# A change to a kernel

A Trainium2 kernel in Tile for eight cores. Each change is traced through the code before it is run; then its result is given, and at the end why.

## The inputs

From the reference program:

~~~python
D_MODEL = 2048
BATCH = 1
SEQ = 512
DEPTH = 2
N_EVEN = (DEPTH + 1) // 2
N_ODD = DEPTH // 2
W_A = D_MODEL // 2
W_B = D_MODEL // 2
HEAD_DIM = 64
CONV_A = 3
CONV_B = 31
W_C = D_MODEL
POOL_WINDOWS = (2, 4, 8, 16)
N_POOL_GROUPS = len(POOL_WINDOWS)
G_C = W_C // N_POOL_GROUPS
EVEN_IN = 4 * W_A + 3 * W_B
ODD_IN = 2 * W_C
EPS = 1e-6
kernel_name = "hybrid_shortconv_conformer_pool_sandwich"
_drawn_inputs = setup_float32
def setup_float32(seed: int = 0) -> dict:
    key = jax.random.key(0)
    ks = jax.random.split(key, 24)
    f32 = jnp.float32
    def nrm(k, shape, scale):
        return jax.random.normal(k, shape, f32) * scale
    def gain(k, shape):
        return 1.0 + 0.05 * jax.random.normal(k, shape, f32)
    return {
        "x": jax.random.normal(ks[0], (BATCH, SEQ, D_MODEL), f32),
        "e_norm_pre": gain(ks[1], (N_EVEN, D_MODEL)),
        "e_norm_post": gain(ks[2], (N_EVEN, D_MODEL)),
        "e_w_in": nrm(ks[3], (N_EVEN, D_MODEL, EVEN_IN), D_MODEL ** -0.5),
        "e_a_conv": nrm(ks[4], (N_EVEN, CONV_A, W_A), CONV_A ** -0.5),
        "e_b_conv": nrm(ks[5], (N_EVEN, CONV_B, W_B), CONV_B ** -0.5),
        "e_b_conv_bias": nrm(ks[6], (N_EVEN, W_B), 0.02),
        "e_b_ln_g": gain(ks[7], (N_EVEN, W_B)),
        "e_b_ln_b": nrm(ks[8], (N_EVEN, W_B), 0.02),
        "e_w_out": nrm(ks[9], (N_EVEN, W_A + W_B, D_MODEL), (W_A + W_B) ** -0.5),
        "o_norm_pre": gain(ks[10], (N_ODD, D_MODEL)),
        "o_norm_post": gain(ks[11], (N_ODD, D_MODEL)),
        "o_w_in": nrm(ks[12], (N_ODD, D_MODEL, ODD_IN), D_MODEL ** -0.5),
        "o_c_w": nrm(ks[13], (N_ODD, N_POOL_GROUPS, G_C, G_C), G_C ** -0.5),
        "o_c_b": nrm(ks[14], (N_ODD, N_POOL_GROUPS, G_C), 0.02),
        "o_c_scale": gain(ks[15], (N_ODD, W_C)),
        "o_w_out": nrm(ks[16], (N_ODD, W_C, D_MODEL), W_C ** -0.5),
    }
def setup_float32(seed=0):
    import zlib
    import numpy as np
    out = dict(_drawn_inputs(seed))
    spreads = {}
    factors = {'e_b_conv_bias': 3.101, 'e_b_ln_b': 6.75}
    for name, (base, spread) in spreads.items():
        noise = np.random.default_rng([zlib.crc32(name.encode()), seed]).standard_normal(out[name].shape)
        drawn = base * np.exp(spread * noise) if base else spread * noise
        out[name] = __import__('jax').numpy.asarray(drawn.astype(out[name].dtype))
    for name, factor in factors.items():
        out[name] = (out[name] * factor).astype(out[name].dtype)
    return out
def setup_inputs():
    return {k: jnp.asarray(v).astype(jnp.bfloat16) for k, v in setup_float32(0).items()}
~~~

## The kernel

This version passes the check below. Lines that stand in the diff are not repeated here, as marked.

~~~python
# ... lines 1 to 6 stand in the diff
ALL = ("core_a", "core_b", "hbm")
EPS = 1e-6
D = 2048
WB = 1024
def input_shard_spec():
    return {
        "e_norm_post": (None, ALL),
        "e_a_conv": (None, None, ALL),
        "e_b_conv": (None, None, ALL),
        "e_b_conv_bias": (None, ALL),
        "e_b_ln_g": (None, ALL),
        "e_b_ln_b": (None, ALL),
        "e_w_out": (None, None, ALL),
        "o_norm_pre": (None, ALL),
        "o_norm_post": (None, ALL),
        "o_c_w": (None, ("core_a", "core_b"), None, "hbm"),
        "o_c_b": (None, ("core_a", "core_b"), "hbm"),
# ... lines 24 to 29 stand in the diff
    f32 = mybir.dt.float32
    i32 = mybir.dt.int32
# ... lines 32 to 38 stand in the diff
    with (
        tc.tile_pool(name="sb", bufs=1) as P,
        tc.tile_pool(name="wk", bufs=2) as W,
        tc.tile_pool(name="pacc", bufs=4, space=PSUM) as PA,
        tc.tile_pool(name="ptr", bufs=2, space=PSUM) as PT,
        tc.tile_pool(name="pms", bufs=2, space=PSUM) as PM,
    ):
        xt = P.tile([64, 2048], bf, name="xt")
        hT = [P.tile([128, 8, 16, 32], bf, name=f"hT{h}") for h in range(2)]
        w0 = [P.tile([128, 16, 128], bf, name=f"w0_{b}") for b in range(7)]
        wo0 = P.tile([128, 16, 256], bf, name="wo0")
        w1 = [P.tile([128, 16, 256], bf, name=f"w1_{b}") for b in range(2)]
        cw = P.tile([128, 4, 256], bf, name="cw")
        wo1 = P.tile([128, 16, 256], bf, name="wo1")
        xo = P.tile([128, 4, 256], bf, name="xo")
        gp0 = P.tile([128, 256], bf, name="gp0")
        gp1 = P.tile([128, 256], bf, name="gp1")
        g0r = P.tile([16, 128], bf, name="g0r")
# ... lines 57 to 69 stand in the diff
        xv = x[0].rearrange("(t p) d -> p t d", p=128)
        wv = ins["e_w_in"][0].rearrange("(k p) (b n) -> p k b n", p=128, b=7)
        AX_, AB_, AC_, AZ_, BV_, BG_, BZ_ = range(7)
        dma = nc.sync.dma_start
        dma(out=xt[0:32], in_=x[0][bass.ds(pid * 32, 32), :])
        dma(out=xt[32:64], in_=x[0][bass.ds(pid * 32 + 256, 32), :])
        dma(out=g0r[:], in_=ins["e_norm_pre"][0].rearrange("(k p) -> k p", p=128))
        def load_w0(b, k0, k1):
            return dma(out=w0[b][:, k0:k1], in_=wv[:, k0:k1, b, bass.ds(pid * 128, 128)])
        load_w0(BG_, 0, 8)
        load_w0(BG_, 8, 16)
        held = [load_w0(BV_, 0, 8)]
        rows = {}
        nrow = 0
        nc.vector.memset(prm[:], 0.0)
        for name, ap in (
            ("bconv", ins["e_b_conv"][0]),
            ("bbias", ins["e_b_conv_bias"][:, :]),
            ("aconv", ins["e_a_conv"][0]),
            ("lng", ins["e_b_ln_g"][:, :]),
            ("lnb", ins["e_b_ln_b"][:, :]),
            ("g1", ins["o_norm_pre"][0].rearrange("(k p) -> k p", p=128)),
            ("cb", ins["o_c_b"][0, 0].rearrange("(k p) -> k p", p=128)),
            ("cs", ins["o_c_scale"][0].rearrange("(k p) -> k p", p=128)),
        ):
            n = ap.shape[0]
            rows[name] = nrow
            dma(out=prm[nrow : nrow + n, :], in_=ap)
# ... lines 98 to 104 stand in the diff
        dma(out=gp1[:], in_=ins["o_norm_post"][0].partition_broadcast(128))
        wo0v = ins["e_w_out"][0].rearrange("(k p) n -> p k n", p=128)
        w1v = ins["o_w_in"][0].rearrange("(k p) (b n) -> p k b n", p=128, b=2)
        wo1v = ins["o_w_out"][0].rearrange("(k p) n -> p k n", p=128)
        for k0 in (8, 0):
            paced.append(dma(out=wo0[:, k0 : k0 + 8], in_=wo0v[:, k0 : k0 + 8]))
        for b in range(2):
            for k0 in (0, 8):
# ... lines 113 to 119 stand in the diff
            after(paced[i], paced[i - 2])
        ident = P.tile([128, 128], bf, name="ident")
        ones = P.tile([128, 128], bf, name="ones")
        mhalf = P.tile([128, 2], f32, name="mhalf")
        nc.vector.memset(ones[:], 1.0)
        nc.vector.memset(mhalf[:], -0.5)
        nc.gpsimd.affine_select(
# ... lines 127 to 150 stand in the diff
        hx = [P.tile([128, 16, 32], bf, name=f"hx{h}") for h in range(2)]
        def xnorm():
            pp = PM.tile([128, 512], f32, name="pm")
            nc.tensor.matmul(pp[:, 0:16], lhsT=g0r[:], rhs=ident[0:16, 0:16], start=True, stop=True)
            nc.vector.tensor_copy(g0c[:], pp[:, 0:16])
            ss = P.tile([64, 2], f32, name="ss")
            junk = P.tile([64, 2, 1024], bf, name="junk")
            nc.scalar.activation(junk[:, 0], xt[:, 0:1024], AF.Square, scale=D ** -0.5, accum_out=ss[:, 0:1])
            nc.vector.tensor_tensor_reduce(
                out=junk[:, 1], in0=xt[:, 1024:2048], in1=xt[:, 1024:2048], op0=ALU.mult, op1=ALU.add,
                scale=1.0 / D, scalar=0.0, accum_out=ss[:, 1:2],
            )
            ms = P.tile([64, 1], f32, name="ms")
            nc.vector.scalar_tensor_tensor(
                out=ms[:], in0=ss[:, 0:1], scalar=EPS, in1=ss[:, 1:2], op0=ALU.add, op1=ALU.add
            )
            r = P.tile([64, 1], f32, name="r0")
            pw(r[:], ms[:])
            dr = P.tile([64, 64], bf, name="dr")
            nc.vector.tensor_scalar(out=dr[:], in0=ident[0:64, 0:64], scalar1=r[:, 0:1], scalar2=None, op0=ALU.mult)
            ps = [PT.tile([128, 8, 64], f32, name="pT") for _ in range(2)]
            for k in range(16):
                nc.tensor.matmul(
                    ps[k // 8][:, k % 8], lhsT=xt[:, k * 128 : k * 128 + 128], rhs=dr[:], start=True, stop=True
                )
            for h in range(2):
                for i in range(2):
                    last = nc.vector.tensor_tensor(
                        out=hx[h][:, 8 * i : 8 * i + 8], in0=ps[i][:, :, 32 * h : 32 * h + 32],
                        in1=g0c[:, 8 * i : 8 * i + 8].unsqueeze(2).to_broadcast([128, 8, 32]), op=ALU.mult,
                    )
                cc.remote_dma_broadcast_einops(
                    hT[h][:].rearrange("p r k t -> p r (k t)"), hx[h][:].rearrange("p k t -> p (k t)"),
                    remote_sem=sem(), repeat="R p f -> S p R f",
                )
                cc.wait_inc(S[-1], 16, acquire=[hT[h][:]])
            after(gate, last)
        pc = P.tile([128, 64], f32, name="pc")
        def params():
            pp = PM.tile([128, 512], f32, name="pm")
            nc.tensor.matmul(pp[:, 0:64], lhsT=prm[:], rhs=ident[0:64, 0:64], start=True, stop=True)
            nc.scalar.copy(pc[:], pp[:, 0:64])
        def col(name, i=0):
            c = rows[name] + i
            return pc[:, c : c + 1]
        dgB = [P.tile([128, 128], bf, name=f"dgB{j}") for j in range(31)]
        dgA = [P.tile([128, 128], bf, name=f"dgA{j}") for j in range(3)]
        def diags():
            for j in range(31):
                nc.vector.tensor_scalar(
                    out=dgB[j][:], in0=ident[:], scalar1=col("bconv", j), scalar2=0.5, op0=ALU.mult, op1=ALU.mult
                )
            for j in range(3):
                nc.vector.tensor_scalar(
                    out=dgA[j][:], in0=ident[:], scalar1=col("aconv", j), scalar2=None, op0=ALU.mult
                )
        yst = [P.tile([128, 4], f32, name=f"yst{q}") for q in range(4)]
        def xstat():
            for q in range(4):
                jk = W.tile([128, 256], bf, name="jk")
                nc.scalar.activation(jk[:], xo[:, q], AF.Square, scale=D ** -0.5, accum_out=yst[q][:, 3:4])
        glu = P.tile([128, 30 + 512], bf, name="glu")
# ... lines 213 to 225 stand in the diff
        def convB(h):
            ps = PA.tile([128, 512], f32, name="acc")
            for j in range(31):
                nc.tensor.matmul(
                    ps[:, 0:256], lhsT=dgB[j][:], rhs=glu[:, 256 * h + j : 256 * h + j + 256],
                    start=(j == 0), stop=(j == 30),
                )
            sq = P.tile([128, 256], bf, name="sq", bufs=2)
            nc.scalar.activation(cbt[h][:], ps[:, 0:256], AF.Identity, bias=col("bbias"))
            nc.scalar.activation(sq[:], ps[:, 0:256], AF.Square, bias=col("bbias"))
            return sq
        def lnstat(h, sq):
            pst = PM.tile([128, 512], f32, name="pm")
            for tt in range(2):
                sl = slice(tt * 128, tt * 128 + 128)
                nc.tensor.matmul(pst[:, tt : tt + 1], lhsT=cbt[h][:, sl], rhs=ones[:, 0:1], start=True, stop=True)
# ... lines 242 to 249 stand in the diff
            nc.vector.tensor_reduce(out=dst, in_=src.rearrange("p r f -> p f r"), axis=AX.X, op=ALU.add)
        def lnscal(h):
            sm = W.tile([128, 4], f32, name="lsm")
            sum8(sm[:], lnr[h][:])
            mu = W.tile([128, 2], f32, name="lmu")
            nc.vector.tensor_scalar(out=mu[:], in0=sm[:, 0:2], scalar1=1.0 / WB, scalar2=None, op0=ALU.mult)
            ex = W.tile([128, 2], f32, name="lex")
            nc.vector.tensor_scalar(
                out=ex[:], in0=sm[:, 2:4], scalar1=1.0 / WB, scalar2=EPS, op0=ALU.mult, op1=ALU.add
            )
            m2 = W.tile([128, 2], f32, name="lm2")
            nc.vector.tensor_tensor(out=m2[:], in0=mu[:], in1=mu[:], op=ALU.mult)
            var = W.tile([128, 2], f32, name="lvar")
            nc.vector.tensor_tensor(out=var[:], in0=ex[:], in1=m2[:], op=ALU.subtract)
            nc.vector.tensor_scalar(out=var[:], in0=var[:], scalar1=EPS, scalar2=None, op0=ALU.max)
            a = W.tile([128, 2], f32, name="la")
            pw(a[:], var[:])
            b = W.tile([128, 2], f32, name="lb")
            nc.vector.scalar_tensor_tensor(
                out=b[:], in0=mu[:], scalar=-1.0, in1=a[:], op0=ALU.mult, op1=ALU.mult
            )
            dg = P.tile([128, 2, 2, 128], bf, name="ldg", bufs=2)
            for tt in range(2):
                for i, s in enumerate((a, b)):
                    nc.vector.tensor_scalar(
                        out=dg[:, i, tt], in0=ident[:], scalar1=s[:, tt : tt + 1], scalar2=None, op0=ALU.mult
                    )
            return dg
        def lnapply(h, dg, sbz):
            pb = PM.tile([128, 512], f32, name="pm")
            for i in range(2):
                nc.tensor.matmul(
                    pb[:, i * 256 : i * 256 + 256], lhsT=ones[:], rhs=dg[:, i].rearrange("p t f -> p (t f)"),
                    start=True, stop=True,
                )
            t1 = P.tile([128, 256], f32, name="lt1", bufs=2)
            nc.vector.tensor_tensor(out=t1[:], in0=cbt[h][:], in1=pb[:, 0:256], op=ALU.mult)
            nc.vector.tensor_tensor(out=t1[:], in0=t1[:], in1=pb[:, 256:512], op=ALU.add)
            sy = P.tile([128, 256], bf, name="lsy", bufs=2)
            nc.scalar.activation(sy[:], t1[:], AF.Silu, scale=col("lng"), bias=col("lnb"))
            ub = P.tile([128, 256], bf, name="ub", bufs=2)
            nc.vector.tensor_tensor(out=ub[:], in0=sy[:], in1=sbz[:], op=ALU.mult)
            cc.remote_dma_broadcast_einops(uB[h][:], ub[:], remote_sem=sem(), repeat="R p f -> S p R f")
            cc.wait_inc(S[-1], 16, acquire=[uB[h][:]])
        def mm0(h, b):
            ps = PA.tile([128, 512], f32, name="acc")
            for k in range(16):
                nc.tensor.matmul(
                    ps[:, 0:256].rearrange("p (r t) -> p r t", r=8), lhsT=w0[b][:, k], rhs=hT[h][:, :, k],
                    start=(k == 0), stop=(k == 15),
                )
            return ps
        def silu_of(ps, name):
            t = P.tile([128, 256], bf, name=name, bufs=2)
            nc.scalar.activation(t[:], ps[:, 0:256], AF.Silu)
            return t
        saz = {}
        axs = {}
        def ax(h):
            ps = mm0(h, AX_)
            axs[h] = P.tile([128, 256], bf, name="axs", bufs=2)
            nc.scalar.copy(axs[h][:], ps[:, 0:256])
        def ac(h):
            ps = mm0(h, AC_)
            nc.vector.tensor_tensor(
                out=acx[:, 2 + 256 * h : 258 + 256 * h], in0=ps[:, 0:256], in1=axs[h][:], op=ALU.mult
# ... lines 316 to 354 stand in the diff
                scale=2.0 / D, scalar=0.0, accum_out=st[:, 1:2],
            )
            jk3 = W.tile([128, 256], bf, name="jk3")
            nc.scalar.activation(jk3[:], yg[:], AF.Square, scale=D ** -0.5, accum_out=st[:, 2:3])
# ... lines 359 to 376 stand in the diff
            )
            b = W.tile([128, 1], f32, name="yb")
            nc.vector.scalar_tensor_tensor(
# ... lines 380 to 477 stand in the diff
                )
            jk = W.tile([128, 256], bf, name="jk")
            nc.scalar.activation(jk[:], ps[:, 0:256], AF.Square, scale=D ** -0.5, accum_out=st[:, 0:1])
# ... lines 481 to 562 stand in the diff
~~~

## The check

Each version is built for the chip and then run in the instruction-level simulator with its race detector on. The run must end, and the outputs must be finite and agree with the reference within bounds. A version can fail by a data race, a semaphore race, a deadlock, NaN or inf, wrong values, a read of memory that it has not written, or a refusal by the build. The simulator fills memory that was never written with NaN and refuses most reads of bytes that still belong to an earlier tile. Tile gives a tile its slot at its first write; tiles of one tag take their slots in the order in which the code first writes them, while other ready work may be reordered; a deadlock over slots is found when the kernel is built.

## Change 1, to the kernel above

~~~diff
--- before.py
+++ after.py
@@ -1,6 +1,10 @@
 import contextlib
+import ml_dtypes
+import numpy as np
 from concourse import mybir
 import concourse.bass as bass
+from concourse.libnrt import PhysicalAddress
+from concourse.replica_groups import get_dma_mask_from_physical, logical_to_physical_core_id
 AF = mybir.ActivationFunctionType
 ALU = mybir.AluOpType
 AX = mybir.AxisListType
@@ -24,6 +28,16 @@
         "o_c_scale": (None, ALL),
         "o_w_out": (None, None, ALL),
     }
+def pool_bands():
+    i, o = np.arange(128)[:, None], np.arange(128)[None, :]
+    out = np.zeros((4, 128, 3, 128), np.float32)
+    for g in range(4):
+        w = 2 << g
+        inside = ((i <= o) & (o - i < w)).astype(np.float32)
+        out[g, :, 0] = inside / w - (i == o)
+        out[g, :, 1] = (o - (i - 128) < w).astype(np.float32) / w
+        out[g, :, 2] = inside / np.minimum(o + 1, w) - (i == o)
+    return out.astype(ml_dtypes.bfloat16)
 def kernel(tc, ins, outs):
     nc = tc.nc
     bf = mybir.dt.bfloat16
@@ -32,7 +46,7 @@
     x, out = ins["x"], outs[0]
     pid = nc.partition_id()
     PSUM = bass.MemoryType.PSUM
-    PE = mybir.EngineType.PE
+    ET = mybir.EngineType
     SYNC = mybir.DependencyInfo(mybir.DependencyClass.Sync, mybir.DependencyReason.DATA)
     def after(inst, other):
         tc.add_manual_dep(inst.ins, other.ins.name, SYNC, reason="pace")
@@ -57,13 +71,14 @@
         prm = P.tile([64, 128], bf, name="prm")
         uA = [P.tile([128, 8, 256], bf, name=f"uA{h}") for h in range(2)]
         uB = [P.tile([128, 8, 256], bf, name=f"uB{h}") for h in range(2)]
-        h1 = [P.tile([128, 2, 8, 2, 128], bf, name=f"h1_{h}") for h in range(2)]
-        pl = [P.tile([128, 8, 2, 256], bf, name=f"pl{h}") for h in range(2)]
+        h1 = [P.tile([128, 8, 2, 128], bf, name=f"h1_{q}") for q in range(4)]
+        pp = [P.tile([128, 2, 128], bf, name=f"pp{q}") for q in range(4)]
+        band = P.tile([128, 3, 128], bf, name="band")
         u1 = [
             hT[q // 2].rearrange("p r k t -> p (r k t)").rearrange("p (q r c t) -> p q r c t", q=2, r=8, c=2)[:, q % 2]
             for q in range(4)
         ]
-        orx = [pl[q // 2].rearrange("p r c f -> p (r c f)").rearrange("p (q r f) -> p q r f", q=2, r=8)[:, q % 2] for q in range(4)]
+        orx = [P.tile([128, 8, 256], bf, name=f"orx{q}") for q in range(4)]
         lnr = [P.tile([128, 8, 4], f32, name=f"lnr{h}") for h in range(2)]
         ysr = [P.tile([128, 8, 4], f32, name=f"ysr{q}") for q in range(4)]
         zsr = [P.tile([128, 8, 1], f32, name=f"zsr{q}") for q in range(4)]
@@ -98,7 +113,7 @@
             nrow += n
         gate = load_w0(BV_, 8, 16)
         paced = [gate]
-        for b in (AX_, AC_, AZ_, AB_, BZ_):
+        for b in (AX_, BZ_, AC_, AZ_, AB_):
             paced.append(load_w0(b, 0, 16))
         paced.append(dma(out=xo[:], in_=xv[:, :, bass.ds(pid * 256, 256)]))
         dma(out=gp0[:], in_=ins["e_norm_post"][0].partition_broadcast(128))
@@ -113,7 +128,11 @@
                 paced.append(
                     dma(out=w1[b][:, k0 : k0 + 8], in_=w1v[:, k0 : k0 + 8, b, bass.ds(pid * 256, 256)])
                 )
-        paced.append(dma(out=cw[:], in_=ins["o_c_w"][0, 0].rearrange("(k p) n -> p k n", p=128)))
+        cwv = ins["o_c_w"][0, 0].rearrange("(j k p) n -> p j k n", p=128, j=2)
+        for j in range(2):
+            paced.append(dma(out=cw[:, 2 * j : 2 * j + 2], in_=cwv[:, bass.ds((pid + j) % 2, 1)]))
+        bands = nc.inline_tensor(pool_bands(), name="pool_bands")
+        paced.append(dma(out=band[:], in_=bands[bass.ds(pid // 2, 1)]))
         for k0 in (0, 8):
             paced.append(dma(out=wo1[:, k0 : k0 + 8], in_=wo1v[:, k0 : k0 + 8]))
         for i in range(2, len(paced)):
@@ -127,24 +146,6 @@
             out=ident[:], in_=ones[:], pattern=[[-1, 128]], compare_op=ALU.is_equal,
             fill=0.0, base=0, channel_multiplier=1,
         )
-        wtab = P.tile([128, 8], f32, name="wtab")
-        for g in range(4):
-            nc.vector.memset(wtab[:, 2 * g : 2 * g + 2], float(2 << g))
-        win = P.tile([128, 5], f32, name="win")
-        posr = P.tile([128, 15], f32, name="posr")
-        for s in range(15):
-            nc.vector.memset(posr[:, s : s + 1], 1.0 / (s + 1))
-        corr = P.tile([128, 15], f32, name="corr")
-        def window():
-            nc.vector.tensor_copy(win[:, 0:1], wtab[:, bass.ds(pid, 1)])
-            nc.vector.reciprocal(win[:, 1:2], win[:, 0:1])
-            for j in range(3):
-                nc.vector.tensor_scalar(
-                    out=win[:, 2 + j : 3 + j], in0=win[:, 0:1], scalar1=float(4 << j), scalar2=None, op0=ALU.is_ge
-                )
-            nc.vector.tensor_scalar(
-                out=corr[:], in0=posr[:], scalar1=win[:, 0:1], scalar2=1.0, op0=ALU.mult, op1=ALU.max
-            )
         def pw(dst, src):
             nc.gpsimd.tensor_tensor(out=dst, in0=src, in1=mhalf[0 : src.shape[0], 0 : src.shape[1]], op=ALU.pow)
         g0c = P.tile([128, 16], f32, name="g0c")
@@ -213,13 +214,15 @@
         acx = P.tile([128, 2 + 512], bf, name="acx")
         nc.vector.memset(glu[:, 0:30], 0.0)
         nc.vector.memset(acx[:, 0:2], 0.0)
-        def gv(h):
+        ths = {}
+        def gat(h):
             pg = mm0(h, BG_)
-            th = P.tile([128, 256], bf, name=f"th{h}")
-            nc.scalar.activation(th[:], pg[:, 0:256], AF.Tanh, scale=0.5)
+            ths[h] = P.tile([128, 256], bf, name=f"th{h}")
+            nc.scalar.activation(ths[h][:], pg[:, 0:256], AF.Tanh, scale=0.5)
+        def val(h):
             pv = mm0(h, BV_)
             nc.vector.scalar_tensor_tensor(
-                out=glu[:, 30 + 256 * h : 286 + 256 * h], in0=th[:], scalar=1.0, in1=pv[:, 0:256],
+                out=glu[:, 30 + 256 * h : 286 + 256 * h], in0=ths[h][:], scalar=1.0, in1=pv[:, 0:256],
                 op0=ALU.add, op1=ALU.mult,
             )
         cbt = [P.tile([128, 256], bf, name=f"cb{h}") for h in range(2)]
@@ -242,8 +245,6 @@
                 nc.tensor.matmul(pst[:, 2 + tt : 3 + tt], lhsT=sq[:, sl], rhs=ones[:, 0:1], start=True, stop=True)
             st = W.tile([128, 4], f32, name="lst")
             nc.vector.tensor_copy(st[:], pst[:, 0:4])
-            return st
-        def lnsend(h, st):
             cc.remote_dma_broadcast_einops(lnr[h][:], st[:], remote_sem=sem(), repeat="R p f -> S p R f")
             cc.wait_inc(S[-1], 16, acquire=[lnr[h][:]])
         def sum8(dst, src):
@@ -316,39 +317,45 @@
             )
         def az(h):
             saz[h] = silu_of(mm0(h, AZ_), "saz")
-        def ab(h):
+        czs = {}
+        def aconv(h):
             pca = PA.tile([128, 512], f32, name="acc")
             for j in range(3):
                 nc.tensor.matmul(
                     pca[:, 0:256], lhsT=dgA[j][:], rhs=acx[:, 256 * h + j : 256 * h + j + 256],
                     start=(j == 0), stop=(j == 2),
                 )
-            cz = P.tile([128, 256], bf, name="cz", bufs=2)
-            nc.vector.tensor_tensor(out=cz[:], in0=pca[:, 0:256], in1=saz[h][:], op=ALU.mult)
-            ps = mm0(h, AB_)
+            czs[h] = P.tile([128, 256], bf, name="cz", bufs=2)
+            nc.vector.tensor_tensor(out=czs[h][:], in0=pca[:, 0:256], in1=saz[h][:], op=ALU.mult)
+        def ab(h, ps):
             ua = P.tile([128, 256], bf, name="ua", bufs=2)
-            nc.vector.tensor_tensor(out=ua[:], in0=ps[:, 0:256], in1=cz[:], op=ALU.mult)
+            nc.vector.tensor_tensor(out=ua[:], in0=ps[:, 0:256], in1=czs[h][:], op=ALU.mult)
             cc.remote_dma_broadcast_einops(uA[h][:], ua[:], remote_sem=sem(), repeat="R p f -> S p R f")
             cc.wait_inc(S[-1], 16, acquire=[uA[h][:]])
         def bz(h):
             return silu_of(mm0(h, BZ_), "sbz")
         ygt = {}
-        def l0out(q, a_first=False):
+        lps = {}
+        def l0mm(q, ks):
             h, tt = q // 2, q % 2
-            ps = PA.tile([128, 512], f32, name="acc")
-            order = list(range(16)) if a_first else list(range(8, 16)) + list(range(8))
-            for i, k in enumerate(order):
+            if q not in lps:
+                lps[q] = PA.tile([128, 512], f32, name="acc")
+            for k in ks:
                 src = uA[h][:, k] if k < 8 else uB[h][:, k - 8]
                 nc.tensor.matmul(
-                    ps[:, 0:256], lhsT=src[:, tt * 128 : tt * 128 + 128], rhs=wo0[:, k],
-                    start=(i == 0), stop=(i == 15),
-                )
+                    lps[q][:, 0:256], lhsT=src[:, tt * 128 : tt * 128 + 128], rhs=wo0[:, k],
+                    start=(k == 8), stop=(k == 7),
+                )
+        B_ROWS, A_ROWS = range(8, 16), range(8)
+        def l0st1(q):
+            ps = lps[q]
             yg = P.tile([128, 256], bf, name=f"yg{q}")
             ygt[q] = yg
-            st = yst[q]
+            nc.vector.tensor_tensor(out=yg[:], in0=ps[:, 0:256], in1=gp0[:], op=ALU.mult)
             jk = W.tile([128, 256], bf, name="jk")
-            nc.vector.tensor_tensor(out=yg[:], in0=ps[:, 0:256], in1=gp0[:], op=ALU.mult)
-            nc.scalar.activation(jk[:], ps[:, 0:256], AF.Square, scale=D ** -0.5, accum_out=st[:, 0:1])
+            nc.scalar.activation(jk[:], ps[:, 0:256], AF.Square, scale=D ** -0.5, accum_out=yst[q][:, 0:1])
+        def l0st2(q):
+            st, yg = yst[q], ygt[q]
             jk2 = W.tile([128, 256], bf, name="jk2")
             nc.vector.tensor_tensor_reduce(
                 out=jk2[:], in0=yg[:], in1=xo[:, q], op0=ALU.mult, op1=ALU.add,
@@ -359,18 +366,17 @@
             cc.remote_dma_broadcast_einops(ysr[q][:], st[:], remote_sem=sem(), repeat="R p f -> S p R f")
             cc.wait_inc(S[-1], 16, acquire=[ysr[q][:]])
         x1 = [P.tile([128, 256], f32, name=f"x1_{q}") for q in range(4)]
-        vb = P.tile([128, 2, 16 + 512], f32, name="vb")
-        nc.vector.memset(vb[:, :, 0:16], 0.0)
-        own = P.tile([128, 2, 2, 256], bf, name="own")
-        def h1make(q):
-            h, qq = q // 2, q % 2
-            yg = ygt[q]
-            sm = W.tile([128, 4], f32, name="ysm")
+        vn = [P.tile([128, 256], bf, name=f"vn{q}") for q in range(4)]
+        r1s, sms, r2s = {}, {}, {}
+        def h1a(q):
+            sm = sms[q] = P.tile([128, 4], f32, name=f"ysm{q}")
             sum8(sm[:], ysr[q][:])
             ms = W.tile([128, 1], f32, name="yms")
             nc.vector.tensor_scalar(out=ms[:], in0=sm[:, 0:1], scalar1=EPS, scalar2=None, op0=ALU.add)
-            r1 = W.tile([128, 1], f32, name="yr1")
-            pw(r1[:], ms[:])
+            r1s[q] = P.tile([128, 1], f32, name=f"yr1_{q}")
+            pw(r1s[q][:], ms[:])
+        def h1b(q):
+            sm, r1 = sms[q], r1s[q]
             a = W.tile([128, 1], f32, name="ya")
             nc.vector.scalar_tensor_tensor(
                 out=a[:], in0=sm[:, 2:3], scalar=r1[:, 0:1], in1=sm[:, 1:2], op0=ALU.mult, op1=ALU.add
@@ -380,98 +386,104 @@
                 out=b[:], in0=a[:], scalar=r1[:, 0:1], in1=sm[:, 3:4], op0=ALU.mult, op1=ALU.add
             )
             nc.vector.tensor_scalar(out=b[:], in0=b[:], scalar1=0.0, scalar2=EPS, op0=ALU.max, op1=ALU.add)
-            r2 = W.tile([128, 1], f32, name="yr2")
-            pw(r2[:], b[:])
+            r2s[q] = P.tile([128, 1], f32, name=f"yr2_{q}")
+            pw(r2s[q][:], b[:])
+        hps = {}
+        def h1c(q):
+            yg = ygt[q]
             dg = W.tile([128, 2, 128], bf, name="ydg")
-            nc.scalar.mul(dg[:, 0], ident[:], r2[:, 0:1])
+            nc.scalar.mul(dg[:, 0], ident[:], r2s[q][:, 0:1])
             nc.vector.tensor_scalar(
-                out=dg[:, 1], in0=ident[:], scalar1=r1[:, 0:1], scalar2=r2[:, 0:1], op0=ALU.mult, op1=ALU.mult
-            )
-            ps = PT.tile([128, 8, 64], f32, name="pT").rearrange("p a b -> p (a b)")
+                out=dg[:, 1], in0=ident[:], scalar1=r1s[q][:, 0:1], scalar2=r2s[q][:, 0:1],
+                op0=ALU.mult, op1=ALU.mult,
+            )
+            ps = hps[q] = PT.tile([128, 8, 64], f32, name="pT").rearrange("p a b -> p (a b)")
             for c in range(2):
                 o = ps[:, c * 128 : c * 128 + 128]
                 cs = slice(c * 128, c * 128 + 128)
                 nc.tensor.matmul(o, lhsT=xo[:, q, cs], rhs=dg[:, 0], start=True, stop=False)
                 nc.tensor.matmul(o, lhsT=yg[:, cs], rhs=dg[:, 1], start=False, stop=True)
+        def h1d(q):
+            h, qq = q // 2, q % 2
+            ps = hps[q]
             hs = W.tile([128, 2, 128], bf, name="hs")
             nc.scalar.mul(hs[:, 0], ps[:, 0:128], col("g1", 0))
             nc.vector.tensor_scalar(out=hs[:, 1], in0=ps[:, 128:256], scalar1=col("g1", 1), scalar2=None, op0=ALU.mult)
-            cc.remote_dma_broadcast_einops(h1[h][:, qq], hs[:], remote_sem=sem(), repeat="R p c f -> S p R c f")
-            cc.wait_inc(S[-1], 16, acquire=[h1[h][:, qq]])
+            cc.remote_dma_broadcast_einops(h1[q][:], hs[:], remote_sem=sem(), repeat="R p c f -> S p R c f")
+            cc.wait_inc(S[-1], 16, acquire=[h1[q][:]])
+        def h1e(q):
             nc.vector.scalar_tensor_tensor(
-                out=x1[q][:], in0=yg[:], scalar=r1[:, 0:1], in1=xo[:, q], op0=ALU.mult, op1=ALU.add
-            )
-        def mm1(h, b, c, qs, o):
-            n = len(qs)
+                out=x1[q][:], in0=ygt[q][:], scalar=r1s[q][:, 0:1], in1=xo[:, q], op0=ALU.mult, op1=ALU.add
+            )
+        def vmm(q):
+            ps = PA.tile([128, 512], f32, name="acc")
             for k in range(16):
                 nc.tensor.matmul(
-                    o.rearrange("p (q t) -> p q t", q=n), lhsT=w1[b][:, k, c * 128 : c * 128 + 128],
-                    rhs=h1[h][:, qs[0] : qs[0] + n, k // 2, k % 2], start=(k == 0), stop=(k == 15),
-                )
-        def vmm(h, qs):
-            n = 128 * len(qs)
-            lo = 16 + 256 * h + 128 * qs[0]
+                    ps[:, 0:256], lhsT=h1[q][:, k // 2, k % 2], rhs=w1[0][:, k], start=(k == 0), stop=(k == 15)
+                )
+            nc.scalar.copy(vn[q][:], ps[:, 0:256])
+        pds = {}
+        def p2p(dst_of, src, s, target_of):
+            for arm in tc.SwitchCoreId([ET.Pool], n=128):
+                r = arm.logical % 8
+                phys = logical_to_physical_core_id(arm.logical - r + target_of(r))
+                pa = PhysicalAddress.from_phys(phys)
+                mask = get_dma_mask_from_physical(arm.pa.phys, phys)
+                cc.remote_dma(
+                    dst_of(r), src, remote_sem=s, pid=pa.pnc, routing_id=pa.rid, dma_engine_mask=mask
+                )
+                yield r, mask
+        def pool(q):
+            ps = PM.tile([128, 512], f32, name="pm")
             for c in range(2):
-                ps = PA.tile([128, 512], f32, name="acc")
-                mm1(h, 0, c, qs, ps[:, 0:n])
-                nc.scalar.copy(vb[:, c, lo : lo + n], ps[:, 0:n])
-        def pool(h):
-            v = lambda lo, n: vb[:, :, 16 + 256 * h + lo : 16 + 256 * h + lo + n]
-            s = P.tile([128, 2, 272], f32, name="s2")
-            q = P.tile([128, 2, 272], f32, name="s4")
-            nc.vector.tensor_tensor(out=s[:, :, 2:272], in0=v(-14, 270), in1=v(-15, 270), op=ALU.add)
-            for j, (a, b, lo) in enumerate(((s, q, 4), (q, s, 8), (s, q, 16))):
-                d = 2 << j
-                nc.vector.scalar_tensor_tensor(
-                    out=b[:, :, lo:272], in0=a[:, :, lo - d : 272 - d], scalar=win[:, 2 + j : 3 + j],
-                    in1=a[:, :, lo:272], op0=ALU.mult, op1=ALU.add,
-                )
-            if h == 0:
-                for c in range(2):
-                    nc.vector.tensor_tensor(out=q[:, c, 16:31], in0=q[:, c, 16:31], in1=corr[:], op=ALU.mult)
-            pd = P.tile([128, 2, 256], bf, name="pd", bufs=2)
-            nc.vector.scalar_tensor_tensor(
-                out=pd[:], in0=q[:, :, 16:272], scalar=win[:, 1:2], in1=v(0, 256), op0=ALU.mult, op1=ALU.subtract
-            )
-            cc.remote_dma_broadcast_einops(pl[h][:], pd[:], remote_sem=sem(), repeat="R p c f -> S p R c f")
-            cc.wait_inc(S[-1], 16, acquire=[pl[h][:]])
+                o = ps[:, c * 128 : c * 128 + 128]
+                cs = slice(c * 128, c * 128 + 128)
+                nc.tensor.matmul(o, lhsT=vn[q][:, cs], rhs=band[:, 2 if q == 0 else 0], start=True, stop=(q == 0))
+                if q:
+                    nc.tensor.matmul(o, lhsT=vn[q - 1][:, cs], rhs=band[:, 1], start=False, stop=True)
+            pd = pds[q] = P.tile([128, 2, 128], bf, name=f"pd{q}")
+            nc.vector.tensor_copy(pd[:].rearrange("p c f -> p (c f)"), ps[:, 0:256])
+            s = sem()
+            for r, mask in p2p(lambda r: pp[q][:], pd[:], s, lambda r: r ^ 1):
+                cc.wait_inc(s, mask.bit_count(), acquire=[pp[q][:]])
         zst = {}
-        def zside(h):
-            zs = P.tile([128, 2, 256], bf, name=f"zs{h}")
-            zst[h] = zs
+        def zmm(q):
+            zs = zst[q] = P.tile([128, 2, 128], bf, name=f"zs{q}")
+            ps = PA.tile([128, 512], f32, name="acc")
             for c in range(2):
-                ps = PA.tile([128, 512], f32, name="acc")
-                mm1(h, 1, c, (0, 1), ps[:, 0:256])
-                nc.scalar.activation(zs[:, c], ps[:, 0:256], AF.Silu)
+                for k in range(16):
+                    nc.tensor.matmul(
+                        ps[:, c * 128 : c * 128 + 128], lhsT=w1[1][:, k, c * 128 : c * 128 + 128],
+                        rhs=h1[q][:, k // 2, k % 2], start=(k == 0), stop=(k == 15),
+                    )
+            nc.scalar.activation(zs[:].rearrange("p c f -> p (c f)"), ps[:, 0:256], AF.Silu)
+            for c in range(2):
                 nc.vector.tensor_scalar(
                     out=zs[:, c], in0=zs[:, c], scalar1=col("cs", c), scalar2=None, op0=ALU.mult
                 )
-        def gown(h):
-            nc.vector.tensor_copy(
-                own[:].rearrange("p r c f -> p (r c f)"),
-                pl[h][:].rearrange("p r c f -> p (r c f)")[:, bass.ds((pid // 2) * 1024, 1024)],
-            )
         def gmm(q):
-            h, qq = q // 2, q % 2
-            sl = slice(qq * 128, qq * 128 + 128)
-            us = P.tile([128, 2, 128], bf, name="us", bufs=2)
+            us = P.tile([128, 2, 128], bf, name=f"us{q}")
             ps = PM.tile([128, 512], f32, name="pm")
             for c in range(2):
                 o = ps[:, c * 128 : c * 128 + 128]
                 for k in range(4):
+                    src = pds[q] if k < 2 else pp[q]
                     nc.tensor.matmul(
-                        o, lhsT=cw[:, k, c * 128 : c * 128 + 128], rhs=own[:, k // 2, k % 2, sl],
+                        o, lhsT=cw[:, k, c * 128 : c * 128 + 128], rhs=src[:, k % 2],
                         start=(k == 0), stop=(k == 3),
                     )
+            for c in range(2):
                 nc.vector.scalar_tensor_tensor(
-                    out=us[:, c], in0=o, scalar=col("cb", c), in1=zst[h][:, c, sl], op0=ALU.add, op1=ALU.mult
+                    out=us[:, c], in0=ps[:, c * 128 : c * 128 + 128], scalar=col("cb", c), in1=zst[q][:, c],
+                    op0=ALU.add, op1=ALU.mult,
                 )
             cc.remote_dma_broadcast_einops(u1[q][:], us[:], remote_sem=sem(), repeat="R p c f -> S p R c f")
             cc.wait_inc(S[-1], 16, acquire=[u1[q][:]])
+        y1g = {}
         def l1out(q):
             ps = PA.tile([128, 512], f32, name="acc")
             st = W.tile([128, 1], f32, name="zst")
-            yg = P.tile([128, 256], f32, name="y1g", bufs=2)
+            yg = y1g[q] = P.tile([128, 256], f32, name=f"y1g{q}")
             for k in range(16):
                 nc.tensor.matmul(
                     ps[:, 0:256], lhsT=u1[q][:, k // 2, k % 2], rhs=wo1[:, k], start=(k == 0), stop=(k == 15)
@@ -481,82 +493,120 @@
             nc.vector.tensor_tensor(out=yg[:], in0=ps[:, 0:256], in1=gp1[:], op=ALU.mult)
             cc.remote_dma_broadcast_einops(zsr[q][:], st[:], remote_sem=sem(), repeat="R p f -> S p R f")
             cc.wait_inc(S[-1], 16, acquire=[zsr[q][:]])
-            return yg
-        def l1fin(q, yg):
+        def l1fin(q):
             sm = W.tile([128, 1], f32, name="zsm")
             sum8(sm[:], zsr[q][:])
             nc.vector.tensor_scalar(out=sm[:], in0=sm[:], scalar1=EPS, scalar2=None, op0=ALU.add)
             r = W.tile([128, 1], f32, name="zr")
             pw(r[:], sm[:])
-            o = P.tile([128, 256], bf, name="o", bufs=2)
+            o = P.tile([128, 256], bf, name=f"o{q}")
             nc.vector.scalar_tensor_tensor(
-                out=o[:], in0=yg[:], scalar=r[:, 0:1], in1=x1[q][:], op0=ALU.mult, op1=ALU.add
-            )
-            cc.remote_dma_broadcast_einops(orx[q][:], o[:], remote_sem=sem(), repeat="R p f -> S p R f")
-            cc.wait_inc(S[-1], 16, acquire=[orx[q][:]])
+                out=o[:], in0=y1g[q][:], scalar=r[:, 0:1], in1=x1[q][:], op0=ALU.mult, op1=ALU.add
+            )
+            s = sem()
+            total = 4 * 16 + 4 * 8
+            for rank, mask in p2p(lambda r: orx[q][:, r], o[:], s, lambda r: 0):
+                assert mask.bit_count() == (16 if rank < 4 else 8)
+                if rank == 0:
+                    cc.wait_inc(s, total, acquire=[orx[q][:]])
             dma(out=out[0, q * 128 : q * 128 + 128, :].rearrange("p (r f) -> p r f", r=8), in_=orx[q][:])
         S = []
         with tc.collective(
             replica_groups=[list(range(8))],
-            shared_outs=[t[:] for g in (hT, uA, uB, h1, pl, lnr, ysr, zsr) for t in g],
-            sems=30,
+            shared_outs=[t[:] for g in (hT, uA, uB, h1, pp, orx, lnr, ysr, zsr) for t in g],
+            sems=32,
         ) as cc:
             pool_sems = list(cc.sems)
             def sem():
                 S.append(pool_sems[len(S)])
                 return S[-1]
-            with tc.manual_schedule(engines={PE}):
+            with tc.manual_schedule(engines={ET.PE, ET.DVE, ET.Activation, ET.Pool}):
                 xnorm()
                 params()
                 diags()
-                gv(0)
+                gat(0)
+                val(0)
+                gat(1)
                 sq = convB(0)
-                lnsend(0, lnstat(0, sq))
+                val(1)
+                lnstat(0, sq)
                 ax(0)
-                window()
-                gv(1)
+                sq = convB(1)
                 dg0 = lnscal(0)
+                sbz0 = bz(0)
+                lnstat(1, sq)
+                lnapply(0, dg0, sbz0)
                 ac(0)
                 az(0)
-                ab(0)
-                sbz0 = bz(0)
-                lnapply(0, dg0, sbz0)
+                xstat()
+                dg1 = lnscal(1)
+                aconv(0)
+                ab(0, mm0(0, AB_))
+                sbz1 = bz(1)
+                lnapply(1, dg1, sbz1)
                 ax(1)
                 ac(1)
-                sq = convB(1)
-                lnsend(1, lnstat(1, sq))
-                xstat()
-                l0out(0)
-                l0out(1)
-                dg1 = lnscal(1)
+                l0mm(0, B_ROWS)
+                l0mm(0, A_ROWS)
+                l0st1(0)
+                l0st2(0)
                 az(1)
-                ab(1)
-                h1make(0)
-                h1make(1)
-                sbz1 = bz(1)
-                lnapply(1, dg1, sbz1)
-                vmm(0, (0, 1))
+                aconv(1)
+                ps = mm0(1, AB_)
+                h1a(0)
+                h1b(0)
+                ab(1, ps)
+                l0mm(1, B_ROWS)
+                l0mm(1, A_ROWS)
+                l0st1(1)
+                h1c(0)
+                h1d(0)
+                l0st2(1)
+                l0mm(2, B_ROWS)
+                l0mm(3, B_ROWS)
+                l0mm(2, A_ROWS)
+                h1a(1)
+                l0st1(2)
+                h1b(1)
+                l0mm(3, A_ROWS)
+                l0st2(2)
+                h1c(1)
+                h1d(1)
+                l0st1(3)
+                l0st2(3)
+                h1e(0)
+                vmm(0)
+                h1a(2)
+                h1b(2)
                 pool(0)
-                l0out(2, True)
-                l0out(3, True)
-                zside(0)
-                h1make(2)
-                gown(0)
+                h1a(3)
+                h1c(2)
+                h1d(2)
+                h1b(3)
+                zmm(0)
+                h1c(3)
+                h1d(3)
+                vmm(1)
+                pool(1)
+                h1e(1)
+                zmm(1)
                 gmm(0)
-                h1make(3)
                 gmm(1)
-                vmm(1, (0,))
-                vmm(1, (1,))
-                pool(1)
-                zside(1)
-                gown(1)
+                h1e(2)
+                h1e(3)
+                vmm(2)
+                pool(2)
+                vmm(3)
+                pool(3)
+                zmm(2)
+                zmm(3)
                 gmm(2)
                 gmm(3)
-                yg = l1out(0)
-                l1fin(0, yg)
-                yg = l1out(1)
-                l1fin(1, yg)
-                yg = l1out(2)
-                l1fin(2, yg)
-                yg = l1out(3)
-                l1fin(3, yg)
+                l1out(0)
+                l1out(1)
+                l1fin(0)
+                l1out(2)
+                l1fin(1)
+                l1out(3)
+                l1fin(2)
+                l1fin(3)
~~~

### Trace

**Step 1. The hunks in order.**
- Imports: numpy, `ml_dtypes`, `PhysicalAddress` and the mask helpers are added.
- `pool_bands` builds a [4,128,3,128] bf16 table, and `PE` becomes `ET`.
- Tiles: `h1` becomes four [128,8,2,128] tiles. `pl` goes, `pp` and `band` arrive, and `orx` gets its own storage.
- Loads: BZ moves up. `cw` loads in two halves, own half first, and `band` is loaded by `pid // 2`.
- `wtab`, `win`, `posr`, `corr` and `window` go.
- `gv` splits into `gat` and `val`; `lnsend` folds into `lnstat`; `ab` splits into `aconv` and `ab`.
- `l0out` splits into `l0mm`, `l0st1` and `l0st2`; `h1make` splits into `h1a` to `h1e`.
- `vmm` is token-major, `pool` uses band matmuls and `p2p`, and `zmm` and `gmm` work per quarter.
- `l1fin` sends only to rank 0. Semaphores go from 30 to 32, and four engines are scheduled by hand.

**Step 2. Names and removed blocks.** Does any use of `window`, `win`, `vb`, `own` or `PE` survive? The new `pool` and `gmm` use none, and the schedule reads `engines={ET.PE, ET.DVE, ET.Activation, ET.Pool}`. `xnorm` and `params` assign a local `pp`, which shadows the list only inside them. `pool` never assigns `pp`, so it reaches the list.

**Step 3. Space.** Per partition, `h1` stays 16 KiB, and `orx` takes 16 KiB where `pl` took 16 KiB. Additions: `pp` 2048, `band` 768, `vn` 2048, `us` +1024, `y1g` +2048, `o` +1024 bytes; `pd` and `zs` do not grow. Removals: `vb` 4224, `own` 2048, `s2` and `s4` 4352. The total falls, apart from small padded columns. PSUM keeps 4+2+2 banks.

**Step 4. Semaphores.** Calls to `sem()`: xnorm 2, lnstat 2, lnapply 2, ab 2, l0st2 4, h1d 4, pool 4, gmm 4, l1out 4, l1fin 4. The sum is 32, as `sems=32` gives. Each is used for one transfer kind and one half or quarter, so on one core no two waits share one.

**Step 5. Band values.** For q=0, column o holds `inside / min(o+1, w) - (i == o)`: the mean over available tokens minus the token. For later quarters, band 0 covers tokens of the same quarter. Band 1 takes previous-quarter tokens with o-i+128 < w; with w=16 and o=0 that is i from 113 to 127, 15 tokens, plus token 0 in band 0, making 16. The matmul is `lhsT=vn[q][:, cs]` (tokens by channels) against band (tokens by tokens), giving channels by tokens, as `pd` expects. 1/w is exact in bf16; 1/3 and similar round slightly. `vn` is now bf16, a small loss.

**Step 6. Group matmul order.** `cw` blocks 0 and 1 come from half `pid % 2`, and blocks 2 and 3 from `(pid+1) % 2`. `gmm` takes `pds[q]` for k<2 and `pp[q]` for k≥2. The partner is `r ^ 1`, whose 256 channels are the other half of the group. The halves match.

**Step 7. DMA operand shapes.** `cwv[:, bass.ds((pid + j) % 2, 1)]` is [128,1,2,256] against [128,2,256], and `bands[bass.ds(pid // 2, 1)]` is [1,128,3,128] against [128,3,128]. Element counts agree and only unit dims differ. Whether the builder accepts unit dims is not in the printed lines; this stays a modest risk.

**Step 8. PSUM groups.** In `pool`, c=0 finishes before c=1 issues `start=True`. The Trainium skill's PSUM page says such a start clears the bits of the bank, not its data, so finished c=0 columns remain. `zmm` and `gmm` likewise finish c=0 first. `l0mm` runs k=8..15 then 0..7, with `start=(k == 8), stop=(k == 7)`; quarters 2 and 3 are open together in two separate `acc` tiles, hence separate banks.

**Step 9. Slots under four ordered engines.** Does an `acc` reader stand behind the write that needs its slot? First trips: gat(0), val(0), gat(1), convB(0) fill four slots; val(1) needs gat(0)'s Tanh, earlier in program order. Middle: `l0mm(2)` and `l0mm(3)` take two slots after `l0st1(1)`, and `l0st1(2)`, `l0st1(3)` precede `vmm(0)`. Last: each `l1out` drains its own. `ps = mm0(1, AB_)` is read by `ab(1, ps)` before another `acc` tile is written. `pm` and `pT` readers also precede the second following write: `h1d(2)` precedes `h1c(3)`. Apart from `after(gate, last)`, whose `last` does not need `gate`'s load, every dependence points backward in the code, so no cycle appears.

**Step 10. Data order.** convB(0) reads `glu` columns 0..285, written by the memset and val(0). convB(1) reads 256..541, after val(1). aconv(0) reads `acx` 0..257, after ac(0). `yst` column 3 comes from xstat, ahead of `l0st2(0)`. `r1s`, `r2s` and `ygt` are each set before use.

**Step 11. `u1` over `hT`.** Can a peer's `gmm` land in `hT` while a local `mm0` reads it? A peer's gmm(0) needs vmm(0), which needs `h1[0]` from all eight cores. The local h1d(0) follows h1c(0), whose matmuls come after `mm0(1, AB_)`, the last reader of `hT`. The TensorE page states that matmuls complete in program order, so the `h1` arrival covers both halves.

**Step 12. `pp` exchange.** The wait count is the local sending mask's `bit_count()`, while the increments come from the partner's mask. The assertion in `l1fin` expects 16 engines within ranks 0–3 and 8 from ranks 4–7 toward rank 0, so the mask depends on distance; the pair is mutually near, so the two counts should be equal. The helper's body is not printed.

**Step 13. Final gather.** Rank r writes `orx[q][:, r]` on rank 0; increments total 4·16+4·8 = 96, equal to `total`. Rank 0 therefore waits for everything. The following `dma(out=out[0, ...], in_=orx[q][:])` is outside the arm test, so ranks 1–7 also run it, over an `orx` that nobody filled there. Their `out` receives the fill value. Whether those copies are judged is not in the printed lines. Only rank 0's wait exists, so the code intends rank 0's output as the result. If the others count, the failure is NaN.

**Step 14. Weighing.** Arithmetic, semaphores, slots and aliasing close. The riskiest new access is the `orx` read on ranks 1–7; for rank 0 it closes by `cc.wait_inc(s, total, acquire=[orx[q][:]])`. Behind it stand the unit-dim DMA operands. The forecast is a pass, with NaN from the other ranks' output as the main alternative.

Verdict before the run: it passes the check (chance of passing: 68 in 100).

### Result

The version read memory that it had not written, or went out of bounds.

~~~text
concourse.bass_interp.WorkerFailure: Worker process crashed during simulation: 2 (exit code 1), 3 (exit code 1), 4 (exit code 1), 5 (exit code 1), 6 (exit code 1), 7 (exit code 1), 8 (exit code 1)
Worker 2 raised RuntimeError: Attempt to read data for sbuf tensor orx0_149 (id: 39) accessed memory that's uninitialized
(The other workers' errors are in this exception's `raised`, and on stderr.)
~~~

## Trying a fix

Step 13 found this: workers 2 to 8 are ranks 1 to 7, and worker 2's `orx0_149` is `orx[0]`, filled only on rank 0. The unguarded output `dma` reads it everywhere. The copy must run only in rank 0's arm, on Pool, the engine that `SwitchCoreId` names.

~~~diff
--- before.py
+++ after.py
@@ -510,5 +510,7 @@
                 if rank == 0:
                     cc.wait_inc(s, total, acquire=[orx[q][:]])
-            dma(out=out[0, q * 128 : q * 128 + 128, :].rearrange("p (r f) -> p r f", r=8), in_=orx[q][:])
+                    nc.gpsimd.dma_start(
+                        out=out[0, q * 128 : q * 128 + 128, :].rearrange("p (r f) -> p r f", r=8), in_=orx[q][:]
+                    )
         S = []
         with tc.collective(
~~~

Ranks 1 to 7 no longer read `orx`. A dependent inside an arm waits for that arm's count, so rank 0 copies after all 96 increments. Pool stays behind that wait, but every peer's send for the quarter needs only earlier work of rank 0, so no cycle forms. New risks are a DMA inside a switch arm, and seven unwritten `out` tensors, should the check compare them. Both weigh noticeably. Chance of passing: 60 in 100.

The patched version passed the check.

The pass confirms the guard, and that this check accepts ranks 1 to 7 leaving `out` unwritten; it was not run on a chip. The patch cures the fault and keeps the gather. But "must run only in rank 0's arm, on Pool" overstates: filling `orx` on every core would also do. Issuing from Pool also adds an order: rank 0's Pool work after `l1fin(0)`, such as `l1out(2)`'s send, stands behind the arrival of all slices.

## Why change 1 failed

The rule is the check's own: a DMA copy's read of SBUF bytes never written fails the version. A declared count does not supply data: past the join, the other arms are padded up to the largest total, so the copy was released there. Before the change, `remote_dma_broadcast_einops(orx[q][:], o[:], ...)` filled the tile on each core. On a chip ranks 1 to 7 would copy stale SBUF bytes to their own `out`; the passing run shows that this check does not need those outputs.

The trace in hindsight. Step 13 found the place: it says ranks 1–7 "also run it, over an `orx` that nobody filled there". It then asked only whether those outputs are judged, and named NaN as the alternative. Its sentence "Their `out` receives the fill value" is false: the run stops at the read, so nothing is copied. The check already settles it, because the read itself is a failure before any output is compared. Step 14 repeated the error, closing the access for rank 0 alone and forecasting a pass.

Step 3 counts `orx` as a replacement of `pl`'s 16 KiB, which is right in bytes, but that was the moment to ask who fills the new storage on each core.

Step 11 stands: a peer's gmm(0) needs every core's h1d(0), because vmm(0) reads the full `h1[0]`.

To carry over. When a broadcast becomes a send to one core, check for each remaining reader of the destination that the bytes it reads are written on every core where it runs; under this check most unfilled reads fail even if their output is never compared.
